# A change to a kernel

A Trainium2 kernel in raw Bass. Each change is traced through the code before it is run; then its result is given, and at the end why.

## The inputs

From the reference program:

~~~python
D_MODEL = 1024
BATCH = 1
SEQ = 512
DEPTH = 2
DEC_BATCH = 1
DEC_SEQ = 512
PAST_LEN = 128
GRID_W = 64
HEAD_DIM = 64
EPS = 1e-6
ATTN_HEADS = 8
ATTN_KV_HEADS = 2
Q_BLOCK = 128
ROPE_THETA = 10000.0
GLA_HEADS = 4
GLA_RANK = 16
GLA_TAU = 16.0
GLA_CHUNK = 64
MLSTM_HEADS = 4
MLSTM_CHUNK = 64
ATTN_W = ATTN_HEADS * HEAD_DIM
KV_W = ATTN_KV_HEADS * HEAD_DIM
GLA_W = GLA_HEADS * HEAD_DIM
MLSTM_W = MLSTM_HEADS * HEAD_DIM
MIX_W = ATTN_W + GLA_W + MLSTM_W
D_FF = 2816
CONV_WIDTH = 3
IN_SPLITS = (ATTN_W, KV_W, KV_W,
             GLA_W, GLA_W, GLA_W, GLA_W, 2 * GLA_RANK,
             MLSTM_W, MLSTM_W, MLSTM_W, MLSTM_W, 4 * MLSTM_HEADS)
IN_DIM = sum(IN_SPLITS)
kernel_name = "hybrid_bidir_encoder_heads"
_drawn_inputs = setup_inputs
def setup_inputs(seed: int = 0) -> dict:
    key = jax.random.key(seed)
    ks = jax.random.split(key, 20)
    f32 = jnp.float32
    nrm = lambda k, shape, scale: scale * jax.random.normal(k, shape, f32)
    gain = lambda k, shape: 1.0 + 0.02 * jax.random.normal(k, shape, f32)
    f_bias = jnp.linspace(3.0, 6.0, MLSTM_HEADS, dtype=f32)
    mlstm_gate_b = jnp.concatenate([nrm(ks[9], (DEPTH, 2, MLSTM_HEADS), 0.1),
                                    f_bias + nrm(ks[10], (DEPTH, 2, MLSTM_HEADS), 0.1)], axis=1)
    return {
        'x_prompt': jax.random.normal(ks[0], (BATCH, SEQ, D_MODEL), f32),
        'x_sample': jax.random.normal(ks[1], (DEC_BATCH, DEC_SEQ, D_MODEL), f32),
        'norm_mix_g': gain(ks[2], (DEPTH, D_MODEL)),
        'w_in': nrm(ks[3], (DEPTH, D_MODEL, IN_DIM), D_MODEL ** -0.5),
        'attn_qn_g': gain(ks[4], (DEPTH, HEAD_DIM)),
        'attn_kn_g': gain(ks[5], (DEPTH, HEAD_DIM)),
        'gla_gate_w2': nrm(ks[6], (DEPTH, 2, GLA_RANK, GLA_W), GLA_RANK ** -0.5),
        'gla_gate_b': nrm(ks[7], (DEPTH, 2, GLA_W), 0.1),
        'gla_norm_g': gain(ks[8], (DEPTH, HEAD_DIM)),
        'mlstm_gate_b': mlstm_gate_b,
        'mlstm_norm_g': gain(ks[11], (DEPTH, HEAD_DIM)),
        'w_out': nrm(ks[12], (DEPTH, MIX_W, D_MODEL), MIX_W ** -0.5),
        'norm_ffn_g': gain(ks[13], (DEPTH, D_MODEL)),
        'w_up': nrm(ks[14], (DEPTH, D_MODEL, 2 * D_FF), D_MODEL ** -0.5),
        'conv_w': nrm(ks[15], (DEPTH, CONV_WIDTH, 2 * D_FF), CONV_WIDTH ** -0.5),
        'conv_b': nrm(ks[16], (DEPTH, 2 * D_FF), 0.02),
        'w_down': nrm(ks[17], (DEPTH, D_FF, D_MODEL), D_FF ** -0.5),
    }
def setup_inputs(seed=0):
    import zlib
    import numpy as np
    out = dict(_drawn_inputs(seed))
    spreads = {}
    factors = {'attn_qn_g': 8.0,
     'attn_kn_g': 8.0,
     'gla_gate_b': 2.803,
     'gla_norm_g': 5.219,
     'mlstm_norm_g': 3.19,
     'norm_ffn_g': 2.768,
     'conv_b': 2.809}
    for name, (base, spread) in spreads.items():
        noise = np.random.default_rng([zlib.crc32(name.encode()), seed]).standard_normal(out[name].shape)
        drawn = base * np.exp(spread * noise) if base else spread * noise
        out[name] = jnp.asarray(drawn.astype(out[name].dtype))
    for name, factor in factors.items():
        out[name] = (out[name] * factor).astype(out[name].dtype)
    return out
~~~

## The kernel

This version passes the check below. Parts that the changes do not touch are left out, as marked.

~~~python
from contextlib import ExitStack
import numpy as np
import concourse.bass as bass
from concourse import mybir
from concourse.alu_op_type import AluOpType as ALU
F32 = mybir.dt.float32
F32R = mybir.dt.float32r
U32 = mybir.dt.uint32
ACT = mybir.ActivationFunctionType
AX_X = mybir.AxisListType.X
P = 128
DEPTH = 2
D = 1024
SEQ = 512
NSEQ = 2
T = NSEQ * SEQ
KT = D // P
TT = T // P
SB = SEQ // P
HD = 64
# ... lines 21 to 25 left out
N_ATT = NSEQ * AH * SB
GH = MH = 4
# ... lines 28 to 36 stand in the diff
UNIT = KT * P
AQ, AK, AV = 0, 512, 640
# ... lines 39 to 46 left out
RAW, SPLIT = 3, 4
# ... lines 48 to 53 left out
V_MIX, V_FFN, V_GLAN, V_MLN, V_GB, V_GBI, V_GBF = 0, 8, 16, 17, 18, 22, 23
NVEC = 24
def build(nc, x_in, w_units, w_ffn, vecs, w2p, qkg, convp, rope, gmask, chunkmask, lmask, sel,
          ident_in, x_out):
    ctx = ExitStack()
    with ctx:
        def fixed(name, shape, dt=F32):
            return ctx.enter_context(nc.sbuf_tensor(name, shape, dt))
        def region(size, specs):
            assert sum(int(np.prod(shape[1:])) * 4 + 31 & ~31 for _, shape, _ in specs) <= size, specs[0][0]
            with ExitStack() as phase:
                return [phase.enter_context(nc.sbuf_tensor(n, s, d)) for n, s, d in specs]
        W_BYTES = 2 * SPLIT * UNIT * 4
        H_BYTES = 2 * KT * T * 4
        Q_BYTES = 4 * (2 * 4 * T + TT * (768 + 3 * 256 + MH * (HD + 1)) + T)
        ident = fixed("ident", [P, P])
        ones = fixed("ones", [P, P])
        eps = fixed("eps", [P, 1])
        vec = fixed("vec", [P, NVEC])
        gam = fixed("gam", [P, 2, P], U32)
        cmask = fixed("cmask", [P, SEQ])
        raw = fixed("raw", [P, RAW, UNIT])
# ... lines 76 to 106 stand in the diff
            ("selr", [RROWS, 2 * MH, P], F32R), ("mmask", [P, 2, P], F32),
# ... lines 108 to 114 stand in the diff
        (qkM, qkG, tokA, gv, gg, vaug, co, small) = region(Q_BYTES, [
            ("qkM", [P, 4, T], F32), ("qkG", [P, 4, T], F32), ("tokA", [P, TT, 768], F32),
            ("gv", [P, TT, 256], F32), ("gg", [P, TT, 256], F32),
            ("vaug", [P, TT, MH, HD + 1], F32), ("co", [P, TT, 256], F32),
            ("small", [P, T], F32)])
        (ropec, ropes, tabc, tabs, t1, t2, qkgain, ssq, rqk) = region(4 * KT * T, [
# ... lines 121 to 131 left out
        ps = ctx.enter_context(nc.psum_tensor("ps", [P, 8, 512], F32))
# ... lines 133 to 139 left out
        def msem(name):
            s = sem(name)
            mixers_only.append(s)
            return s
# ... lines 144 to 157 left out
        raw_full = [msem(f"raw_full{i}") for i in range(RAW)]
        hi_ready, lo_ready, unit_used = msem("hi_ready"), msem("lo_ready"), msem("unit_used")
        proj_ready, act_evac, dve_evac = msem("proj_ready"), msem("act_evac"), msem("dve_evac")
        att_consts = msem("att_consts")
        qk_sums, qk_rms, rot_ready = msem("qk_sums"), msem("qk_rms"), msem("rot_ready")
        qk_hi, qk_lo, qkT_psum = msem("qk_hi"), msem("qk_lo"), msem("qkT_psum")
        qkT_act, qkT_dve = msem("qkT_act"), msem("qkT_dve")
# ... lines 165 to 171 stand in the diff
        ktil_psum, ktok_ready, aL_ready = msem("ktil_psum"), msem("ktok_ready"), msem("aL_ready")
        kv_psum, state_ready = msem("kv_psum"), msem("state_ready")
        gat_psum, gat_ready = msem("gat_psum"), msem("gat_ready")
        go_psum, go_evac = msem("go_psum"), msem("go_evac")
        gsq_ready, gss_ready, grms_ready = msem("gsq_ready"), msem("gss_ready"), msem("grms_ready")
        gsig_ready, gla_done = msem("gsig_ready"), msem("gla_done")
        ml_consts, yf_ready, fl_ready = msem("ml_consts"), msem("yf_ready"), msem("fl_ready")
        rc_ready, ct_psum, ct_ready = msem("rc_ready"), msem("ct_psum"), msem("ct_ready")
        qk_psum, rb_psum, mr_ready = msem("qk_psum"), msem("rb_psum"), msem("mr_ready")
        dt_ready, wt_ready, num_psum = msem("dt_ready"), msem("wt_ready"), msem("num_psum")
        sel_ready, R_split = msem("sel_ready"), msem("R_split")
        R_hi = msem("R_hi")
        stk_hi, stk_lo = msem("stk_hi"), msem("stk_lo")
        heads_gated, ml_evac = msem("heads_gated"), msem("ml_evac")
        msq_ready, mss_ready, mrms_ready = msem("msq_ready"), msem("mss_ready"), msem("mrms_ready")
        msig_ready, ml_done = msem("msig_ready"), msem("ml_done")
        mix_psum, mixh_ready, mixl_ready = msem("mix_psum"), msem("mixh_ready"), msem("mixl_ready")
# ... lines 189 to 238 left out
        def _(sp):
# ... lines 240 to 243 left out
            for k in range(KT):
                sp.wait_ge(x_loaded[k], 16)
                sp.dma_start(x_out[:, k, :], x[:, k, :]).then_inc(x_stored, 16)
            with sp.Fori(0, DEPTH) as l:
                sp.dma_start(vec[:], vecs[l]).then_inc(vec_loaded, 16)
                def load_unit(n):
                    if n >= RAW:
                        sp.wait_ge(lo_ready, n - RAW + 1)
                    sp.dma_start(raw[:, n % RAW, :], w_units[l, n]).then_inc(raw_full[n % RAW], 16)
# ... lines 253 to 256 left out
                sp.wait_ge(x_stored, l * (16 * KT) + 16 * KT)
                sp.wait_ge(h_ready, NSEQ * KT)
                sp.dma_start(ropec[:], rope[0]).then_inc(att_consts, 16)
                sp.dma_start(ropes[:], rope[1]).then_inc(att_consts, 16)
                sp.dma_start(qkgain[:], qkg[l]).then_inc(att_consts, 16)
                for n in range(6, N_IN + RAW):
# ... lines 263 to 269 stand in the diff
                load_unit(N_IN + RAW)
                load_unit(N_IN + RAW + 1)
                sp.dma_start(x[:], x_out).then_inc(reloaded, 16)
                for n in range(N_IN + RAW + 2, N_UNITS):
                    load_unit(n)
                sp.wait_ge(mix_psum, 2 * TT)
                sp.dma_start(convs[:], convp[l]).then_inc(conv_loaded, 16)
                def load_ffn(j):
                    for kind in range(3):
                        if isinstance(j, int) and j == 0:
                            sp.wait_ge(lo_ready, N_UNITS)
                        else:
                            sp.wait_ge(f_lo[kind], j)
                        sp.dma_start(raw[:, kind, :], w_ffn[l, j, kind]).then_inc(f_full[kind], 16)
                load_ffn(0)
                sp.wait_ge(f_used[0], 1)
# ... lines 286 to 300 left out
        def _(pe):
# ... lines 302 to 316 left out
            with pe.Fori(0, DEPTH) as l:
# ... lines 318 to 324 left out
                for c in range(len(TOK_COLS)):
                    pe.wait_ge(lo_ready, 2 * c + 2)
                    slot = 2 * c % SPLIT
                    for tt in range(TT):
                        e = c * TT + tt
                        bank_free(e)
                        for k in range(KT):
                            if c == 0 and tt % SB == 0:
                                pe.wait_ge(h_ready, tt // SB * KT + k + 1)
                            tok = slice(tt * P, (tt + 1) * P)
# ... lines 335 to 341 left out
                for u in range(N_TOK, N_IN):
                    pe.wait_ge(lo_ready, u + 1)
                    for s in range(NSEQ):
                        e = E_TOK + 2 * (u - N_TOK) + s
                        bank_free(e)
                        tok = slice(s * SEQ, (s + 1) * SEQ)
# ... lines 348 to 355 left out
                def gate_inputs(d, j, bank):
                    pe.matmul(ps[:, bank, :], w2s[:, d, j // 2 * P:(j // 2 + 1) * P],
                              small[:, j % 2 * SEQ:(j % 2 + 1) * SEQ], start=True, stop=True).then_inc(z_psum, 1)
                for tt in range(TT):
# ... lines 360 to 363 left out
                    for b in range(3):
                        for i in range(4):
                            src = (qd[:, tt % 2, 4 * b + i, :, :] if b < 2 else kd[:, tt % 2, i // 2, i % 2, :, :])
                            tr = pe.transpose(ps[:, tt % 2 * 3 + b, i * P:(i + 1) * P],
                                              src.rearrange("p r d -> p (r d)").bitcast(F32), ident[:])
# ... lines 369 to 379 stand in the diff
                        if i == 0:
                            pe.wait_ge(qkT_act, 2 * TT)
# ... lines 382 to 385 left out
                        keys = slice(s * SEQ, (s + 1) * SEQ)
                        pe.matmul(ps[:, 3 + i % 3, :], q, ks[:, 1, h // 4, keys], start=True, stop=False)
                        pe.matmul(ps[:, 3 + i % 3, :], q, ks[:, 0, h // 4, keys], start=False,
                                  stop=True).then_inc(sc_ready, 1)
                    if 2 <= i < N_ATT + 2:
# ... lines 391 to 397 stand in the diff
                            tr = pe.transpose(ps[:, 6 + v % 2, kt * P:(kt + 1) * P],
                                              prob[:, v % 3, kt * P:(kt + 1) * P], ident[:])
# ... lines 400 to 437 left out
                def scores(d, i):
# ... lines 439 to 442 left out
                    tok = slice(tt * P, (tt + 1) * P)
# ... lines 444 to 448 left out
                def output_tile(d, i):
# ... lines 450 to 454 left out
                    pe.wait_ge(state_ready, d * (NCH - 1) + min(NCH - 1, 4 * (i // 2) + 3))
                    pe.wait_ge(gat_ready, n + 1)
                    if n >= 1:
                        pe.wait_ge(go_evac, n)
                    for h in range(GH):
# ... lines 460 to 464 left out
                        for r in range(4):
                            c = step_of(d, tt % SB * 4 + r)
                            t0 = tt * P + r * CH
                            mm = pe.matmul(ps[r * CH:(r + 1) * CH, bank, cols],
# ... lines 469 to 476 stand in the diff
                for d in range(2):
                    if d == 1:
                        pe.wait_ge(go_evac, TT)
                        pe.wait_ge(gx_used, 16)
# ... lines 481 to 488 stand in the diff
                            if TILES_AFTER[i] == c:
# ... lines 490 to 492 left out
                        if d == 0 and c == KEYS_AT:
                            pe.wait_ge(go_evac, KEY_TILES)
                            state_keys(1, 0)
# ... lines 496 to 502 stand in the diff
                    for tt in range(TT):
# ... lines 504 to 509 left out
                def row_terms(w):
                    s, h, tok, _, _ = head_rows(w)
# ... lines 512 to 552 left out
                for o in range(KT):
# ... lines 554 to 557 left out
                    for s in range(NSEQ):
                        if o == 0:
                            pe.wait_ge(mixl_ready, 3 * SB * (s + 1))
                        tok = slice(s * SEQ, (s + 1) * SEQ)
# ... lines 562 to 614 left out
        def _(act):
# ... lines 616 to 627 left out
            with act.Fori(0, DEPTH) as l:
                chain = [0]
                def link(ins):
                    chain[0] += 1
                    ins.then_inc(act_chain, 1)
                    act.wait_ge(act_chain, chain[0])
# ... lines 634 to 678 left out
                for tt in range(TT + 1):
                    if tt < TT:
# ... lines 681 to 684 left out
                        act.activation(kd[:, tt % 2, 0, :, :, :],
                                       tokA[:, tt, AK:AV].rearrange("p (g d) -> p g d", g=KVH).unsqueeze(2)
                                       .to_broadcast([P, KVH, 2, HD]), ACT.Copy).then_inc(qk_hi, 1)
                    if tt >= 1:
                        u = tt - 1
                        tok = slice(u * P, (u + 1) * P)
                        for b, dst in ((0, qs[:, 0:4, tok]), (2, ks[:, :, :, tok].rearrange("p r g t -> p (r g) t"))):
                            act.wait_ge(qkT_psum, 3 * u + b + 1)
# ... lines 693 to 702 stand in the diff
                        act.wait_ge(nmx_ready, i + 1)
                        if i >= 3:
# ... lines 705 to 721 stand in the diff
                        if v >= 2:
                            act.wait_ge(ao_psum, v - 1)
                        act.activation(pT[:, 1, :, :].rearrange("p k q -> p (k q)"), ps[:, 7, :], ACT.Copy)\
# ... lines 725 to 743 stand in the diff
                        last = CH - 1 if d == 0 else 0
                        act.activation(aL[:, d, ht, :], Gs[d][:, ht, :].rearrange("p (c t) -> p c t", t=CH)[:, :, last],
                                       ACT.Exp, scale=1.0 / GLA_TAU).then_inc(aL_ready, 1)
                        for m, (src, sc) in enumerate(((Gs[d][:, ht, :], 1), (dml[:], 1), (dml[:], 1), (dml[:], -1))):
# ... lines 748 to 751 left out
                                act.wait_ge(gx_used, n - 1)
# ... lines 753 to 758 stand in the diff
                act.wait_ge(yf_ready, 1)
                link(act.activation(fl[:], yf[:], ACT.Abs))
                link(act.activation(fl[:], fl[:], ACT.Exp, scale=-1.0))
# ... lines 762 to 778 stand in the diff
                    s, h, tok, rows, other = head_rows(w)
                    if w >= 2:
                        act.wait_ge(qk_psum, SB * (w - 1))
                    q, k = qkM[rows, h // 2, tok], qkM[rows, 2 + h // 2, tok]
# ... lines 783 to 790 stand in the diff
                act.wait_ge(ct_psum, 2)
                act.activation(EM[:], ps[:, 1, 0:TT * GROWS].rearrange("p (t r) -> p t r", t=TT), ACT.Exp,
                               scale=-1.0).then_inc(ct_ready, 1)
                act.wait_ge(ct_ready, 2)
                for w in range(N_ML):
# ... lines 796 to 801 left out
                    bias = lambda d, i: CT[:, s * SB + i, 32 * d + h:32 * d + h + 1]
# ... lines 803 to 822 left out
                for tt in range(TT):
                    tok = slice(tt * P, (tt + 1) * P)
# ... lines 825 to 889 left out
        def _(dve):
# ... lines 891 to 894 left out
            def add_squares(k, ready, used, count=0):
                dve.wait_ge(ready, count + k + 1)
                if k == 0:
                    ins = dve.tensor_copy(sqsum[:], sq[:, 0, :])
                else:
                    dve.wait_ge(used, count + k)
                    ins = dve.tensor_tensor(sqsum[:], sqsum[:], sq[:, k % 2, :], ALU.add)
# ... lines 902 to 914 left out
            with dve.Fori(0, DEPTH) as l:
                chain = [0]
                def link(ins):
                    chain[0] += 1
                    ins.then_inc(dve_chain, 1)
                    dve.wait_ge(dve_chain, chain[0])
# ... lines 921 to 925 left out
                def norm(n, gain, units):
                    if n == 1:
                        diagonals(rms_ready, 1, rinv_ready, diag_ready)
                    for s in range(NSEQ):
                        if n == 1:
                            dve.wait_ge(rinv_spread, s + 1)
                        tok = slice(s * SEQ, (s + 1) * SEQ)
# ... lines 933 to 1032 left out
                for i in range(N_ATT + 3):
# ... lines 1034 to 1037 left out
                    if 2 <= i < N_ATT + 2:
                        v = i - 2
                        if v % 2 == 0:
                            dve.wait_ge(pT_psum, v + 1)
                            if v >= 2:
                                dve.wait_ge(ao_psum, v - 1)
                            dve.tensor_copy(pT[:, 0, :, :].rearrange("p k q -> p (k q)"), ps[:, 6, :])\
# ... lines 1045 to 1058 stand in the diff
                        if i % 2:
                            ins.then_inc(cum_ready, 1)
                        else:
                            link(ins)
                    if i >= 3:
# ... lines 1064 to 1066 left out
                        dve.tensor_scalar(tokA[:, s * SB + qt, h * HD:(h + 1) * HD], ps[:, v % 3, 0:HD],
                                          rinvp[:, v:v + 1], None, ALU.mult).then_inc(ao_done, 1)
# ... lines 1069 to 1091 stand in the diff
                    gc = Gs[d][:, ht, :].rearrange("p (c t) -> p c t", t=CH)
                    dv = dml[:].rearrange("p (c t) -> p c t", t=CH)
                    shape = [P, NSEQ * NCH, CH]
                    if what == 0:
                        if r >= 1:
                            dve.wait_ge(gx_ready, 4 * r)
                        ins = dve.tensor_tensor(dv, gc[:, :, last:last + 1].to_broadcast(shape), gc, ALU.subtract)
                    else:
                        dve.wait_ge(gx_ready, 4 * r + 2)
                        ins = dve.tensor_tensor(dv, gc, gc[:, :, mid:mid + 1].to_broadcast(shape), ALU.subtract)
                    ins.then_inc(dml_ready, 1)
                def scaled(d, ht, m):
                    r = d * 2 + ht
                    n = 4 * r + m
                    q, k = qkG[:, ht, :], qkG[:, 2 + ht, :]
                    dst, src = ((qtil[d][:, ht, :], q), (ktil[:], k), (qhat[d][:, ht, :], q), (khat[d][:, ht, :], k))[m]
                    dve.wait_ge(gx_ready, n + 1)
                    if m == 1 and r >= 1:
                        dve.wait_ge(ktil_psum, 2 * r)
# ... lines 1111 to 1130 stand in the diff
                        decay_from(1, 1, 1)
                    elif c == KEYS_AT + 3:
                        scaled(1, 1, 2)
                    elif c == KEYS_AT + 4:
                        scaled(1, 1, 3)
                def mlstm_gates(c):
                    if c == 0:
# ... lines 1138 to 1140 left out
                        dve.tensor_scalar(yf[:], small[64:64 + GROWS, :], vec[64:64 + GROWS, V_GBF:V_GBF + 1], None,
                                          ALU.add).then_inc(yf_ready, 1)
# ... lines 1143 to 1153 left out
                    elif c < 13:
                        d, s, running_max = (c - 5) // 4, (c - 5) // 2 % 2, (c - 5) % 2
                        rows, tok = slice(32 * d, 32 * d + MH), slice(s * SEQ, (s + 1) * SEQ)
                        rev = slice(None, None, -1) if d else slice(None)
# ... lines 1158 to 1165 left out
                    else:
                        dve.tensor_tensor(Cr[:], ri[:], Fc[:], ALU.subtract).then_inc(rc_ready, 1)
# ... lines 1168 to 1176 left out
                def take_output(d, i):
                    dve.wait_ge(go_psum, d * TT + i + 1)
                    got = ps[:, 4:6, 0:2 * HD].rearrange("p r (q d) -> p r q d", q=2)
                    acc = oacc[:, tile_of(d, i), :].rearrange("p (q r d) -> p r q d", q=2, r=2)
                    if d == 0:
                        dve.tensor_copy(acc, got).then_inc(go_evac, 1)
# ... lines 1183 to 1188 stand in the diff
                    scaled(0, ht, 1)
                    decay_from(0, ht, 1)
                    scaled(0, ht, 2)
                    scaled(0, ht, 3)
                for d in range(2):
# ... lines 1194 to 1197 left out
                    for c in range(NCH - 1):
                        ci = step_of(d, c)
                        n = d * (NCH - 1) + c
                        decay = aL[:, d, :, :].rearrange("p h (s c) -> p s h c", s=NSEQ)[:, :, :, ci:ci + 1]
                        link(dve.tensor_tensor(gtmp[:].rearrange("p (s h e) -> p s h e", s=2, h=2), st[:, c, :, :, :],
                                               decay.to_broadcast([P, NSEQ, 2, HD]), ALU.mult))
                        dve.wait_ge(kv_psum, n + 1)
                        dve.tensor_tensor(st[:, c + 1, :, :, :].rearrange("p s h e -> p (s h e)"), gtmp[:],
# ... lines 1206 to 1212 stand in the diff
                                if i + 1 < TT:
# ... lines 1214 to 1235 stand in the diff
                def stack_lo(w):
                    s, h, tok, rows, other = head_rows(w)
                    q, k = qkM[rows, h // 2, tok], qkM[rows, 2 + h // 2, tok]
                    qh, kh = qh2[rows, w % 2, :].bitcast(F32), ks2[rows, w % 2, :].bitcast(F32)
                    dve.wait_ge(stk_hi, 3 * (w + 1))
# ... lines 1241 to 1247 stand in the diff
                    dve.wait_ge(num_psum, w + 1)
                    link(dve.tensor_copy(dn[:].unsqueeze(3), num[:, :, :, HD:HD + 1]))
                    link(dve.scalar_tensor_tensor(rc[:], dn[:], -1.0, dn[:], ALU.mult, ALU.max))
# ... lines 1251 to 1253 left out
                    dve.tensor_tensor(t12[:], num[:, :, :, 0:HD], rc[:].unsqueeze(3).to_broadcast([P, 2, SB, HD]),
                                      ALU.mult).then_inc(ml_evac, 1)
# ... lines 1256 to 1258 left out
                    dve.wait_ge(msig_ready, 1)
                    link(dve.tensor_tensor(cs, cs, hs[:], ALU.mult))
                for w in range(N_ML):
                    for d in range(2):
# ... lines 1263 to 1265 left out
                        dve.tensor_tensor(mR[:, d, :].rearrange("p (j t) -> p j t", j=SB),
                                          ps[:, 4 + d, :].rearrange("p (j t) -> p j t", j=SB),
# ... lines 1268 to 1273 stand in the diff
                        dve.wait_ge(qk_psum, SB * w + i + 1)
                        for d in range(2):
                            lo, hi = fwd_or_bwd_range(d, i)
                            dve.wait_ge(dt_ready, 2 * SB * w + 2 * i + d + 1)
                            D_t = Dts[w % 2][:, d, i, lo:hi]
# ... lines 1279 to 1284 stand in the diff
                    dve.tensor_reduce(mss[:, 0, hb * 16:(hb + 1) * 16],
                                      Dt0[:, hb, 0:2, :].rearrange("p a b -> p (a b)").rearrange("p (a d) -> p a d", d=HD),
                                      AX_X, ALU.add).then_inc(mss_ready, 1)
                dve.wait_ge(mrms_ready, 1)
                link(dve.reciprocal(mss[:, 0, :], mss[:, 1, :]))
# ... lines 1290 to 1294 left out
                for tt in range(TT):
                    tok = slice(tt * P, (tt + 1) * P)
                    bank = 4 + tt % 2 * 2
                    dve.wait_ge(mixh_ready, 3 * tt + 1)
                    dve.tensor_tensor(hl[:, 0:4, tok], ps[:, bank, :].rearrange("p (i t) -> p i t", i=4),
                                      hh[:, 0:4, tok].bitcast(F32), ALU.subtract).then_inc(mixl_ready, 1)
# ... lines 1301 to 1441 left out
~~~

## The check

Each version is built for the chip and then run in the instruction-level simulator with its race detector on. The run must end, and the outputs must be finite and agree with the reference within bounds. A version can fail by a data race, a semaphore race, a deadlock, NaN or inf, wrong values, a read of memory that it has not written, or a refusal by the build. The simulator fills memory that was never written with NaN and refuses most reads of bytes that still belong to an earlier tile.

## Change 1, to the kernel above

~~~diff
--- before.py
+++ after.py
@@ -28,9 +28,9 @@
 GLA_TAU = 16.0
 DFF = 2816
 FT = DFF // P
-TILES_AFTER = (4, 5, 7, 9, 11, 13, 14, 14)
-Z_AFTER = (1, 4)
-KEYS_AT = 7
+TILES_AFTER = (2, 3, 6, 7, 10, 11, 14, 14)
+Z_AFTER = (0, 2, 4, 6)
+KEYS_AT = 4
 KEY_TILES = sum(c <= KEYS_AT for c in TILES_AFTER)
 CH = 32
 NCH = SEQ // CH
@@ -76,31 +76,30 @@
         with ExitStack() as w_region:
             whi = w_region.enter_context(nc.sbuf_tensor("whi", [P, SPLIT, KT, P], F32R))
             wlo = w_region.enter_context(nc.sbuf_tensor("wlo", [P, SPLIT, KT, P], F32R))
-        st, oacc, ktok0 = region(W_BYTES, [
-            ("states", [P, NCH, NSEQ, 2, HD], F32), ("oacc", [P, TT, 256], F32), ("ktok0", [P, TT, 256], F32)])
-        qd, kd, G0, e0, w2s = region(W_BYTES, [
+        st, ktok0, oacc = region(W_BYTES, [
+            ("states", [P, NCH, NSEQ, 2, HD], F32), ("ktok0", [P, TT, 256], F32), ("oacc", [P, TT, 256], F32)])
+        qd, kd, G0, G1, w2s = region(W_BYTES, [
             ("qd", [P, 2, AH, 2, HD], F32R), ("kd", [P, 2, 2, KVH, 2, HD], F32R),
-            ("G0", [P, 2, T], F32), ("e0", [P, 2, T], F32), ("w2s", [P, 2, 256], F32)])
-        Dt1, qh2, ql2, ks2 = region(W_BYTES, [
-            ("Dt1", [P, 2, SB, SEQ], F32), ("qh2", [P, 2, SEQ], F32R), ("ql2", [P, 2, SEQ], F32R),
-            ("ks2", [P, 2, SEQ], F32R)])
+            ("G0", [P, 2, T], F32), ("G1", [P, 2, T], F32), ("w2s", [P, 2, 256], F32)])
+        e0, = region(W_BYTES, [("e0", [P, 2, T], F32)])
+        Dt1, qh2, ql2 = region(W_BYTES, [
+            ("Dt1", [P, 2, SB, SEQ], F32), ("qh2", [P, 2, SEQ], F32R), ("ql2", [P, 2, SEQ], F32R)])
         w_hold = ctx.enter_context(nc.sbuf_tensor("w_region", [P, W_BYTES // 4], F32))
         hh, hl = region(H_BYTES, [("hh", [P, KT, T], F32R), ("hl", [P, KT, T], F32R)])
         (qs, ks, prob, pT, nmx, rsum, rinvp) = region(H_BYTES, [
             ("qs", [P, AH, T], F32R), ("ks", [P, 2, KVH, T], F32R),
             ("prob", [P, 3, SEQ], F32), ("pT", [P, 2, SB, P], F32),
             ("nmx", [P, 64], F32), ("rsum", [P, 64], F32), ("rinvp", [P, 64], F32)])
-        (G, gx, dml, ktil, qhat0, khat0, qtil0, qtil1, attT, aL, gss,
-         gtmp) = region(H_BYTES, [
+        (G, gx, dml, ktil, qhat0, khat0, qtil0, qtil1, attT, aL,
+         gtmp, gss) = region(H_BYTES, [
             ("G", [P, 2, T], F32), ("gx", [P, 2, T], F32), ("dml", [P, T], F32), ("ktil", [P, T], F32),
             ("qhat0", [P, 2, T], F32), ("khat0", [P, 2, T], F32),
             ("qtil0", [P, 2, T], F32), ("qtil1", [P, 2, T], F32), ("attT", [P, 2, 2, 2, P], F32),
             ("aL", [P, 2, 2, NSEQ * NCH], F32),
-            ("gss", [P, 2, TT * GH], F32), ("gtmp", [P, 256], F32)])
-        ee = qtil1[:].rearrange("p a (b t) -> p (a b) t", b=2)
+            ("gtmp", [P, 256], F32), ("gss", [P, 2, TT * GH], F32)])
         Gs = (G0, G)
         (yf, ri, fl, Fc, mm_rows, Rs, selr, mmask, CT, EM, mR, Dt0, rc, dn, t12, hs,
-         mss) = region(H_BYTES, [
+         mss, ks2) = region(H_BYTES, [
             ("yf", [GROWS, T], F32), ("ri", [GROWS, T], F32),
             ("fl", [GROWS, T], F32), ("Fc", [GROWS, T], F32), ("mm_rows", [GROWS, T], F32),
             ("Rs", [RROWS, T], F32R),
@@ -108,7 +107,8 @@
             ("CT", [P, TT, GROWS], F32), ("EM", [P, TT, GROWS], F32),
             ("mR", [P, 2, SEQ], F32), ("Dt0", [P, 2, SB, SEQ], F32),
             ("rc", [P, 2, SB], F32), ("dn", [P, 2, SB], F32), ("t12", [P, 2, SB, HD], F32),
-            ("hs", [P, SB, HD], F32), ("mss", [P, 2, TT * MH], F32)])
+            ("hs", [P, SB, HD], F32), ("mss", [P, 2, TT * MH], F32),
+            ("ks2", [P, 2, SEQ], F32R)])
         Rr, Cr = yf, ri
         sels = mR[0:RROWS, :, :].rearrange("p a (b c) -> p (a b) c", c=P)
         h_hold = ctx.enter_context(nc.sbuf_tensor("h_region", [P, H_BYTES // 4], F32))
@@ -165,7 +165,7 @@
         sc_ready, nmx_ready, prob_ready = msem("sc_ready"), msem("nmx_ready"), msem("prob_ready")
         pT_psum, pT_even, pT_odd = msem("pT_psum"), msem("pT_even"), msem("pT_odd")
         ao_psum, ao_done = msem("ao_psum"), msem("ao_done")
-        z_taken, z_abs, ln0_ready = msem("z_taken"), msem("z_abs"), msem("ln0_ready")
+        z_taken, z_abs = msem("z_taken"), msem("z_abs")
         gla_consts, z_psum, ln_ready = msem("gla_consts"), msem("z_psum"), msem("ln_ready")
         la_ready, cum_ready, dml_ready = msem("la_ready"), msem("cum_ready"), msem("dml_ready")
         gx_ready, gx_used = msem("gx_ready"), msem("gx_used")
@@ -263,7 +263,7 @@
                     load_unit(n)
                 sp.wait_ge(proj_ready, E_ALL)
                 sp.dma_start(w2s[:], w2p[l]).then_inc(gla_consts, 16)
-                sp.wait_ge(gla_done, 1)
+                sp.wait_ge(go_evac, 2 * TT)
                 sp.dma_start(sels[:], sel).then_inc(ml_consts, 16)
                 sp.dma_start(mmask[:], lmask).then_inc(ml_consts, 16)
                 sp.wait_ge(ml_done, 1)
@@ -369,11 +369,11 @@
                         tr.then_inc(qkT_psum, 1)
                     if tt in Z_AFTER:
                         pe.wait_ge(gla_consts, 16)
-                        j = 2 * Z_AFTER.index(tt)
-                        if j:
-                            pe.wait_ge(z_taken, 2)
-                        gate_inputs(0, j, 6)
-                        gate_inputs(0, j + 1, 7)
+                        n = Z_AFTER.index(tt)
+                        if n:
+                            pe.wait_ge(z_taken, 2 * n)
+                        gate_inputs(n // 2, n % 2 * 2, 6)
+                        gate_inputs(n // 2, n % 2 * 2 + 1, 7)
                 for i in range(N_ATT + 3):
                     if i < N_ATT:
                         s, h, qt = i // (AH * SB), i // SB % AH, i % SB
@@ -391,7 +391,7 @@
                         v = i - 2
                         pe.wait_ge(prob_ready, v + 1)
                         if v == 0:
-                            pe.wait_ge(z_taken, 4)
+                            pe.wait_ge(z_taken, 8)
                         if v >= 2:
                             pe.wait_ge((pT_even, pT_odd)[v % 2], v // 2)
                         for kt in range(SB):
@@ -469,8 +469,6 @@
                                            qtil[d][half, h // 2, t0:t0 + CH], st[half, c, s, h // 2, :],
                                            start=False, stop=True, skip_group_check=True)
                     mm.then_inc(go_psum, 1)
-                for j in range(4):
-                    gate_inputs(1, j, j)
                 state_keys(0, 0)
                 state_keys(0, 1)
                 pe.wait_ge(ktok_ready, 4)
@@ -481,8 +479,7 @@
                         pe.wait_ge(ktok_ready, 8)
                     for c in range(NCH - 1):
                         chunk_states(d, c)
-                        if c == 3:
-                            pe.wait_ge(la_ready, 4)
+                        if c == 0:
                             pe.wait_ge(gx_used, 8)
                             scores(d, 0)
                         for i in range(TT):
@@ -496,7 +493,7 @@
                     if d == 0:
                         pe.wait_ge(go_evac, TT)
                         state_keys(1, 1)
-                pe.wait_ge(gla_done, 1)
+                pe.wait_ge(go_evac, 2 * TT)
                 pe.wait_ge(ml_consts, 32)
                 pe.wait_ge(rc_ready, 1)
                 for i, src in enumerate((Cr, mm_rows)):
@@ -693,10 +690,11 @@
                             act.activation(dst, ps[:, u % 2 * 3 + b, :].rearrange("p (h t) -> p h t", h=4),
                                            ACT.Copy).then_inc(qkT_act, 1)
                         if u in Z_AFTER:
-                            for j in (2 * Z_AFTER.index(u), 2 * Z_AFTER.index(u) + 1):
-                                act.wait_ge(z_psum, j + 1)
-                                b0 = V_GB + j // 2
-                                act.activation(G0[:, j // 2, j % 2 * SEQ:(j % 2 + 1) * SEQ], ps[:, 6 + j % 2, :],
+                            for n in (2 * Z_AFTER.index(u), 2 * Z_AFTER.index(u) + 1):
+                                act.wait_ge(z_psum, n + 1)
+                                d, ht = n // 4, n // 2 % 2
+                                b0 = V_GB + 2 * d + ht
+                                act.activation((G0, G1)[d][:, ht, n % 2 * SEQ:(n % 2 + 1) * SEQ], ps[:, 6 + n % 2, :],
                                                ACT.Identity, bias=vec[:, b0:b0 + 1]).then_inc(z_taken, 1)
                 for i in range(N_ATT + 2):
                     if i < N_ATT:
@@ -705,17 +703,19 @@
                             act.wait_ge(pT_psum, i - 2)
                         act.activation(prob[:, i % 3, :], ps[:, 3 + i % 3, :], ACT.Exp, bias=nmx[:, i:i + 1],
                                        accum_out=rsum[:, i:i + 1]).then_inc(prob_ready, 1)
-                    if i == 6:
-                        act.wait_ge(z_taken, 4)
+                    d, z = i // 20, (G0, G1)[min(i // 20, 1)]
                     for ht in range(2):
-                        if i == 6:
-                            act.activation(e0[:, ht, :], G0[:, ht, :], ACT.Abs).then_inc(z_abs, 1)
-                        elif i == 10:
-                            act.wait_ge(z_abs, ht + 1)
+                        if i % 20 == 6 and d < 2:
+                            act.wait_ge(z_taken, 8)
+                            if d == 1:
+                                act.wait_ge(la_ready, 2)
+                            act.activation(e0[:, ht, :], z[:, ht, :], ACT.Abs).then_inc(z_abs, 1)
+                        elif i % 20 == 10 and d < 2:
+                            act.wait_ge(z_abs, 4 * d + ht + 1)
                             act.activation(e0[:, ht, :], e0[:, ht, :], ACT.Exp, scale=-1.0).then_inc(z_abs, 1)
-                        elif i == 14:
-                            act.wait_ge(z_abs, 3 + ht)
-                            act.activation(e0[:, ht, :], e0[:, ht, :], ACT.Ln, bias=ones[:, 0:1]).then_inc(ln0_ready, 1)
+                        elif i % 20 == 14 and d < 2:
+                            act.wait_ge(z_abs, 4 * d + 3 + ht)
+                            act.activation(e0[:, ht, :], e0[:, ht, :], ACT.Ln, bias=ones[:, 0:1]).then_inc(ln_ready, 1)
                     v = i - 2
                     if v >= 0 and v % 2 == 1:
                         act.wait_ge(pT_psum, v + 1)
@@ -725,19 +725,6 @@
                            .then_inc(pT_odd, 1)
                 act.wait_ge(ao_done, N_ATT)
                 for d in range(2):
-                    if d == 1:
-                        for j in range(4):
-                            act.wait_ge(z_psum, 4 + j + 1)
-                            b0 = V_GB + 2 + j // 2
-                            ins = act.activation(ee[:, j, :], ps[:, j, :], ACT.Abs, bias=vec[:, b0:b0 + 1])
-                        link(ins)
-                        for hb in range(2):
-                            e = ee[:, 2 * hb:2 * hb + 2, :]
-                            ins = act.activation(e, e, ACT.Exp, scale=-1.0)
-                        link(ins)
-                        for hb in range(2):
-                            e = ee[:, 2 * hb:2 * hb + 2, :]
-                            act.activation(e, e, ACT.Ln, bias=ones[:, 0:1]).then_inc(ln_ready, 1)
                     for ht in range(2):
                         r = d * 2 + ht
                         act.wait_ge(cum_ready, r + 1)
@@ -753,6 +740,7 @@
                             act.activation(gx[:, m % 2, :], src, ACT.Exp, scale=sc / GLA_TAU).then_inc(gx_ready, 1)
                         for b in range(2):
                             act.wait_ge(ktil_psum, 2 * r + b + 1)
+                            act.wait_ge(cum_ready, 4)
                             act.activation(ktok[d][:, 4 * b:4 * b + 4, ht * P:(ht + 1) * P],
                                            ps[:, 4 + b, :].rearrange("p (i c) -> p i c", i=4), ACT.Copy)\
                                .then_inc(ktok_ready, 1)
@@ -762,17 +750,12 @@
                 act.activation(fl[:], fl[:], ACT.Ln, bias=ones[0:GROWS, 0:1]).then_inc(fl_ready, 1)
                 act.wait_ge(rc_ready, 1)
                 act.activation(Rs[0:GROWS, :], Rr[:], ACT.Copy).then_inc(R_hi, 1)
+                act.activation(gg[:], gg[:], ACT.Silu).then_inc(gsig_ready, 1)
+                act.activation(co[:], co[:], ACT.Sigmoid).then_inc(msig_ready, 1)
                 act.wait_ge(go_evac, 2 * TT)
                 for hb in range(2):
                     act.activation(gx[:, hb, :].rearrange("p (t c) -> p t c", t=4), oacc[:, 4 * hb:4 * hb + 4, :],
                                    ACT.Square, scale=HD ** -0.5).then_inc(gsq_ready, 1)
-                act.wait_ge(gss_ready, 2)
-                act.activation(gss[:, 1, :], gss[:, 0, :], ACT.Sqrt, bias=eps[:], scale=1.0 / HD)\
-                   .then_inc(grms_ready, 1)
-                for hb in range(2):
-                    act.activation(gx[:, hb, :].rearrange("p (t c) -> p t c", t=4), gg[:, 4 * hb:4 * hb + 4, :],
-                                   ACT.Sigmoid).then_inc(gsig_ready, 1)
-                act.activation(co[:], co[:], ACT.Sigmoid).then_inc(msig_ready, 1)
                 act.wait_ge(ml_consts, 32)
                 act.activation(selr[:], sels, ACT.Copy).then_inc(sel_ready, 1)
                 def stack_hi(w):
@@ -783,8 +766,10 @@
                     act.activation(qh2[rows, w % 2, :], q, ACT.Copy).then_inc(stk_hi, 1)
                     act.activation(ks2[rows, w % 2, :], k, ACT.Copy).then_inc(stk_hi, 1)
                     act.activation(qh2[other, w % 2, :], q, ACT.Copy).then_inc(stk_hi, 1)
-                act.wait_ge(gla_done, 1)
                 stack_hi(0)
+                act.wait_ge(gss_ready, 2)
+                act.activation(gss[:, 1, :], gss[:, 0, :], ACT.Sqrt, bias=eps[:], scale=1.0 / HD)\
+                   .then_inc(grms_ready, 1)
                 act.wait_ge(ct_psum, 1)
                 act.activation(CT[:], ps[:, 0, 0:TT * GROWS].rearrange("p (t r) -> p t r", t=TT), ACT.Copy)\
                    .then_inc(ct_ready, 1)
@@ -1045,14 +1030,15 @@
                                .then_inc(pT_even, 1)
                         dve.wait_ge(prob_ready, v + 1)
                         link(dve.reciprocal(rinvp[:, v:v + 1], rsum[:, v:v + 1]))
-                    if i in (10, 11):
-                        ht = i - 10
-                        dve.wait_ge(z_abs, ht + 1)
-                        link(dve.tensor_scalar(G0[:, ht, :], G0[:, ht, :], 0.0, None, ALU.min))
-                    elif i in (18, 19):
-                        ht = i - 18
-                        dve.wait_ge(ln0_ready, ht + 1)
-                        link(dve.tensor_tensor(G0[:, ht, :], G0[:, ht, :], e0[:, ht, :], ALU.subtract))
+                    if i in (10, 11, 30, 31):
+                        d, ht, z = i // 20, i % 2, (G0, G1)[i // 20]
+                        dve.wait_ge(z_abs, 4 * d + ht + 1)
+                        link(dve.tensor_scalar(z[:, ht, :], z[:, ht, :], 0.0, None, ALU.min))
+                    elif i in (18, 19, 38, 39):
+                        d, ht, z = i // 20, i % 2, (G0, G1)[i // 20]
+                        dve.wait_ge(ln_ready, 2 * d + ht + 1)
+                        dve.tensor_tensor(z[:, ht, :], z[:, ht, :], e0[:, ht, :], ALU.subtract).then_inc(la_ready, 1)
+                        dve.wait_ge(la_ready, 2 * d + ht + 1)
                     elif 20 <= i < 24:
                         gq = G0[:, (i - 20) // 2, i % 2 * SEQ:(i % 2 + 1) * SEQ]
                         ins = dve.tensor_tensor_scan(gq, cmask[:], gq, 0.0, ALU.mult, ALU.add)
@@ -1069,23 +1055,17 @@
                 dve.wait_ge(ao_done, N_ATT)
                 dve.wait_ge(gla_consts, 16)
                 link(dve.memset(attT[:], 0.0))
-                def log_decay(j):
-                    rev = slice(None, None, -1)
-                    gs = G[:, j // 2, j % 2 * SEQ:(j % 2 + 1) * SEQ]
-                    b0 = V_GB + 2 + j // 2
-                    dve.wait_ge(ln_ready, j // 2 + 1)
-                    link(dve.tensor_scalar(gs, ps[:, j, :], vec[:, b0:b0 + 1], 0.0, ALU.add, ALU.min))
-                    dve.tensor_tensor(gs, gs, ee[:, j, :], ALU.subtract).then_inc(la_ready, 1)
-                    dve.wait_ge(la_ready, j + 1)
-                    if j % 2:
+                def backward_decays():
+                    for ht in range(2):
                         for s in range(NSEQ):
-                            gq = G[:, j // 2, s * SEQ:(s + 1) * SEQ][:, rev]
-                            ins = dve.tensor_tensor_scan(gq, cmask[:], gq, 0.0, ALU.mult, ALU.add)
+                            tok = slice(s * SEQ, (s + 1) * SEQ)
+                            ins = dve.tensor_tensor_scan(G[:, ht, tok][:, ::-1], cmask[:], G1[:, ht, tok][:, ::-1], 0.0,
+                                                         ALU.mult, ALU.add)
                             if s == 0:
                                 link(ins)
                             else:
                                 ins.then_inc(cum_ready, 1)
-                                dve.wait_ge(cum_ready, 2 + j // 2 + 1)
+                                dve.wait_ge(cum_ready, 2 + ht + 1)
                 def decay_from(d, ht, what):
                     r = d * 2 + ht
                     mid, last = (CH // 2 - 1, CH - 1) if d == 0 else (CH // 2, 0)
@@ -1111,20 +1091,18 @@
                     dve.tensor_tensor(dst, src, gx[:, m % 2, :], ALU.mult).then_inc(gx_used, 1)
                     dve.wait_ge(gx_used, n + 1)
                 def backward_gates(c):
-                    if c < 4:
-                        log_decay(c)
-                    elif c == 4:
+                    if c == 0:
                         decay_from(1, 0, 0)
                         scaled(1, 0, 0)
-                    elif c == 5:
+                    elif c == 1:
                         scaled(1, 0, 1)
                         decay_from(1, 0, 1)
-                    elif c == 6:
+                    elif c == 2:
                         scaled(1, 0, 2)
-                    elif c == 7:
+                    elif c == 3:
                         scaled(1, 0, 3)
                         decay_from(1, 1, 0)
-                    elif c == 8:
+                    elif c == KEYS_AT + 1:
                         scaled(1, 1, 0)
                     elif c == KEYS_AT + 2:
                         scaled(1, 1, 1)
@@ -1183,6 +1161,7 @@
                     else:
                         dve.tensor_tensor(acc, acc, got, ALU.add).then_inc(go_evac, 1)
                 dve.wait_ge(cum_ready, 2)
+                backward_decays()
                 for ht in range(2):
                     decay_from(0, ht, 0)
                     scaled(0, ht, 0)
@@ -1206,7 +1185,7 @@
                                           ps[:, 6 + n % 2, 0:256], ALU.add).then_inc(state_ready, 1)
                         dve.wait_ge(state_ready, n + 1)
                         (backward_gates, mlstm_gates)[d](c)
-                        if c == 4:
+                        if c == 1:
                             mask_scores(d, 0)
                         for i in range(TT):
                             if TILES_AFTER[i] == c:
@@ -1214,22 +1193,6 @@
                                     mask_scores(d, i + 1)
                                 take_output(d, i)
                     dve.wait_ge(go_evac, (d + 1) * TT)
-                for hb in range(2):
-                    dve.wait_ge(gsq_ready, hb + 1)
-                    dve.tensor_reduce(gss[:, 0, hb * 16:(hb + 1) * 16],
-                                      gx[:, hb, :].rearrange("p (a d) -> p a d", d=HD), AX_X, ALU.add)\
-                       .then_inc(gss_ready, 1)
-                dve.wait_ge(grms_ready, 1)
-                link(dve.reciprocal(gss[:, 0, :], gss[:, 1, :]))
-                link(dve.tensor_scalar(gss[:, 0, :], gss[:, 0, :], HD ** -0.5, None, ALU.mult))
-                oa = oacc[:].rearrange("p t (h d) -> p (t h) d", d=HD)
-                link(dve.tensor_tensor(oa, oa, gss[:, 0, :].unsqueeze(2).to_broadcast([P, TT * GH, HD]), ALU.mult))
-                dve.wait_ge(gsig_ready, 2)
-                flat = "p t c -> p (t c)"
-                link(dve.tensor_tensor(oacc[:].rearrange(flat), oacc[:].rearrange(flat), gg[:].rearrange(flat), ALU.mult))
-                dve.tensor_tensor(gg[:].rearrange(flat), oacc[:].rearrange(flat), gx[:].rearrange("p a b -> p (a b)"),
-                                  ALU.mult).then_inc(gla_done, 1)
-                dve.wait_ge(gla_done, 1)
                 dve.wait_ge(R_hi, 1)
                 dve.wait_ge(rc_ready, 1)
                 dve.tensor_tensor(Rs[64:RROWS, :], Rr[:], Rs[0:GROWS, :].bitcast(F32), ALU.subtract).then_inc(R_split, 1)
@@ -1241,7 +1204,22 @@
                     dve.tensor_tensor(ql2[rows, w % 2, :], q, qh, ALU.subtract).then_inc(stk_lo, 1)
                     dve.tensor_tensor(ql2[other, w % 2, :], q, qh, ALU.subtract).then_inc(stk_lo, 1)
                     dve.tensor_tensor(ks2[other, w % 2, :], k, kh, ALU.subtract).then_inc(stk_lo, 1)
+                def gla_norm():
+                    oa = oacc[:].rearrange("p t (h d) -> p (t h) d", d=HD)
+                    link(dve.tensor_tensor(oa, oa, gss[:, 0, :].unsqueeze(2).to_broadcast([P, TT * GH, HD]), ALU.mult))
+                    flat = "p t c -> p (t c)"
+                    dve.tensor_tensor(gg[:].rearrange(flat), oacc[:].rearrange(flat), gg[:].rearrange(flat),
+                                      ALU.mult).then_inc(gla_done, 1)
+                for hb in range(2):
+                    dve.wait_ge(gsq_ready, hb + 1)
+                    dve.tensor_reduce(gss[:, 0, hb * 16:(hb + 1) * 16],
+                                      gx[:, hb, :].rearrange("p (a d) -> p a d", d=HD), AX_X, ALU.add)\
+                       .then_inc(gss_ready, 1)
                 stack_lo(0)
+                dve.wait_ge(grms_ready, 1)
+                link(dve.reciprocal(gss[:, 0, :], gss[:, 1, :]))
+                link(dve.tensor_scalar(gss[:, 0, :], gss[:, 0, :], HD ** -0.5, None, ALU.mult))
+                dve.wait_ge(gsig_ready, 1)
                 def normalise(w):
                     s, h = w // MH, w % MH
                     num = ps[:, 6:8, 0:SB * (HD + 1)].rearrange("p d (j e) -> p d j e", j=SB)
@@ -1268,6 +1246,8 @@
                                           mmask[:, d:d + 1, :].to_broadcast([P, SB, P]), ALU.add).then_inc(mr_ready, 1)
                     if w + 1 < N_ML:
                         stack_lo(w + 1)
+                    if w == 0:
+                        gla_norm()
                     if w >= 1:
                         normalise(w - 1)
                     for i in range(SB):
@@ -1279,6 +1259,7 @@
                             dve.scalar_tensor_tensor(D_t, ps[:, i, lo:hi], HD ** -0.5, D_t, ALU.mult,
                                                      ALU.mult).then_inc(wt_ready, 1)
                 normalise(N_ML - 1)
+                dve.wait_ge(gla_done, 1)
                 dve.sem_inc(heads_gated, 1)
                 for hb in range(2):
                     dve.wait_ge(msq_ready, hb + 1)
~~~

### Trace

1. The diff, in order.
 - Schedule constants: `TILES_AFTER`, `Z_AFTER` with four entries, `KEYS_AT` 4.
 - W overlay: `st, ktok0, oacc` reordered; `G1` added; `e0` becomes its own view; `ks2` leaves.
 - H overlay: `gtmp` before `gss`; `ee` removed; `ks2` appended to the mLSTM set.
 - Semaphores: `ln0_ready` removed, `ln_ready` covers both directions. SP and PE wait `go_evac` 2*TT in place of `gla_done`.
 - PE: eight gate inputs into banks 6 and 7 during the transposes; `z_taken` 8; the first scores issue at c==0.
 - ACT: z copies into `G0`/`G1`; Abs/Exp/Ln at i=6, 10, 14 and 26, 30, 34; a new `cum_ready` 4 wait before the `ktok` copies; Silu in place on `gg`; `stack_hi(0)` and Sqrt moved.
 - DVE: min/subtract at i=10, 11, 18, 19 and 30, 31, 38, 39; `backward_decays`; `backward_gates` renumbered; the norm split, with `gla_norm` at w==0.

2. W layout by hand, per partition; each view starts at the region base and W_BYTES is 32768. First set: `st` is 16*2*2*64*4 = 16384, so 0..16384; `ktok0` 8192, so 16384..24576; `oacc` 24576..32768. Second set: `qd` 0..8192; `kd` 8192..12288; `G0` 12288..20480; `G1` 20480..28672; `w2s` 28672..30720. `e0` is 0..8192. Third set: `Dt1` 0..16384, `qh2` 16384..20480, `ql2` 20480..24576. Before the change `ktok0` lay at 24576..32768, clear of `G0`.

3. Does `e0` overwrite `qd` while PE reads it? ACT first writes `e0` at i=6. At u=7 it has waited `qkT_psum, 3 * u + b + 1` with b=2, which is 24, the last transpose group. That line closes it.

4. Gate inputs: tt=0 gives n=0, d=0, ht 0, z_psum 1, 2. tt=2 waits `z_taken` 2. tt=4 gives n=2, direction 1, waits 4. tt=6 waits 6. ACT's n runs 0..7 with d=n//4, ht=n//2%2, matching PE's `gate_inputs(n // 2, n % 2 * 2, ...)`. Banks 6 and 7 are disjoint from the transpose banks 0..5, and `z_taken` 8 guards bank 6 for attention. Closed.

5. Counts in attention: `z_abs` goes 1, 2 (Abs), 3, 4 (Exp), then 5..8 for d=1. ACT waits 4d+ht+1 and 4d+3+ht, which fit. At i=26 ACT rewrites `e0` after `la_ready` 2, posted by DVE at i=18, 19, which waits `ln_ready` 2 from i=14. No cycle. `la_ready` 3, 4 come at i=38, 39.

6. `backward_decays` reads `G1` and writes `G` at H 0..8192, over `qs`. DVE has waited `ao_done` N_ATT, and those outputs follow all score matmuls. It posts `cum_ready` 3 and 4. ACT waits 4 before a `ktok` copy, so the `G1` bytes at 20480..24576 are free. That closes the `G1` part only.

7. What of the other half of `ktok0`? Bytes 16384..20480 are `G0[:, 1, :]`, since 12288 + 4096 = 16384. Tile tt of `ktok0` begins at 16384 + 1024*tt, so tiles 0..3 lie exactly on the ht=1 forward cumulative decay. Who still reads it when ACT writes?

8. ACT, d=0, ht=0, r=0: after the four exps it waits `ktil_psum` 1 and `cum_ready` 4, then runs `act.activation(ktok[d][:, 4 * b:4 * b + 4, ht * P:(ht + 1) * P], ...)`. With b=0 this writes the first 512 bytes of each 1024 in 16384..20480, provided `ktok[0]` is `ktok0`; the tuple's line is left out, but the name, shape and new wait agree with it. ACT then enters ht=1 and reads `Gs[d][:, ht, :]`, that is `G0[:, 1, :]`, for `aL` and for m=0. Those decays have been replaced by keys: times 0..127, 256..383, 512..639 and 768..895 of ht=1.

9. Does DVE also meet this? DVE runs `decay_from(0, 0, 0)`, scaled 0, scaled 1, `decay_from(0, 0, 1)`, scaled 2, scaled 3, and only then `decay_from(0, 1, 0)`, which waits `gx_ready` 4 and reads `gc = Gs[d][:, ht, :]`, again bytes 16384..20480. ACT's copy of b=0 needs `ktil_psum` 1, which PE's key transposes give once scaled m=1 of r=0 is done. Nothing makes ACT wait for `dml_ready` 3 or 4 before the copy; ACT reaches the ht=1 exps only after both copies. `cum_ready` 4 is posted before any forward `decay_from`. In the other direction `gx_ready` 4 precedes the copy in ACT's stream, so it does not order DVE's read behind it either.

10. The second read, `decay_from(0, 1, 1)`, waits `gx_ready` 6, which ACT posts after the copies, so it always sees overwritten bytes. The first read is unordered in both directions with ACT's write. The engines are independent streams, and the Trainium skill's overview calls unsynchronised concurrent access to the same memory a real hazard. So there is an SBUF race between DVE's read and ACT's write, followed by wrong values.

11. Remaining places. H layout of the mLSTM set: Dt0 ends well below `gss`, and with GROWS near 36 `ks2` falls at about 55872..59968, over `qtil1` and `attT`. `stack_hi(0)` follows `act.wait_ge(go_evac, 2 * TT)`, after the last output tile, so those are free. `gss` at 62976 is above every mLSTM tile.

12. `gx` (8192..16384) shares with `fl` and `Fc`; Square follows the `rc_ready` wait. `oacc` at 24576..32768 stays clear of `Dt1`, `qh2` and `ql2`, so the later `gla_norm` keeps its input. Its multiplication is linked, and `gla_done` is waited before `heads_gated`. Silu on `gg` is elementwise in place and posts `gsig_ready` 1, which DVE waits for.

13. Output tiles: tiles 0, 1 need state 3 (c=2), 2, 3 need 7 (c=6), 4, 5 need 11 (c=10), 6, 7 need 15 (c=14); the constants 2, 3, 6, 7, 10, 11, 14, 14 satisfy this. `KEY_TILES` is 2 and DVE takes both by c=3. `scaled(1, 1, 1)` at c=6 waits `ktil_psum` 6, posted at c=4. No cycle shows.

14. Weighing: the `ktok0` move places ACT's first key evacuation on the live ht=1 half of `G0`. The unordered pair, DVE's `decay_from(0, 1, 0)` read against ACT's copy, exists on every schedule, and a detector that follows semaphore order should report it before any output is compared. Wrong values from ACT's own later reads are the runner-up. The forecast is a data race.

Verdict before the run: it fails with a data race (chance of passing: 5 in 100).

### Result

The version failed with a data race.

~~~text
RaceCondition: Single-core race (core 0)
READ(G0) without proper synchronization with prior op WRITE(ktok0) which is Activation instruction #240, but this READ is only synchronized with Activation instructions through #237.
Prior Instruction I-6288 : ACT Activation wait:S[cum_ready]>=4 out=[dt.float32@ktok0_set:[[2048, 128], [256, 4], [1, 128]]] in=[dt.float32@ps_set+2048:[[4096, 128], [1, 512]], 0, 1, 0] func=ActivationFunctionType.Copy  update:S[ktok_ready]++1
Current Instruction I-6293 : ACT Activation wait:S[cum_ready]>=2 out=[dt.float32@aL_set+32:[[128, 128], [1, 32]]] in=[dt.float32@G0_set+1055:[[2048, 128], [32, 32]], 0, 0.0625, 0] func=ActivationFunctionType.Exp  update:S[aL_ready]++1
~~~

## Trying a fix

Step 8 found this: I-6288 is its b=0 write into `ktok0`, waiting `cum_ready` 4, and I-6293 its `aL` read at `G0_set+1055`, the ht=1 half. The first key copy must miss that half. Swapping G0 and G1 does this and keeps `oacc` clear of `qh2`.

~~~diff
--- before.py
+++ after.py
@@ -79,7 +79,7 @@
         st, ktok0, oacc = region(W_BYTES, [
             ("states", [P, NCH, NSEQ, 2, HD], F32), ("ktok0", [P, TT, 256], F32), ("oacc", [P, TT, 256], F32)])
-        qd, kd, G0, G1, w2s = region(W_BYTES, [
+        qd, kd, G1, G0, w2s = region(W_BYTES, [
             ("qd", [P, 2, AH, 2, HD], F32R), ("kd", [P, 2, 2, KVH, 2, HD], F32R),
-            ("G0", [P, 2, T], F32), ("G1", [P, 2, T], F32), ("w2s", [P, 2, 256], F32)])
+            ("G1", [P, 2, T], F32), ("G0", [P, 2, T], F32), ("w2s", [P, 2, 256], F32)])
         e0, = region(W_BYTES, [("e0", [P, 2, T], F32)])
         Dt1, qh2, ql2 = region(W_BYTES, [
~~~

`ktok0` now covers `G1` ht=1, read before `cum_ready` 4, and `G0` ht=0, whose reads precede ACT's copies, given the likely `dml_ready` wait before m=2. `G0` ht=1 moves to 24576..28672 under `oacc`, first written after `gx_ready` 8. `st` meets only `G1` ht=0, already scanned. The total is unchanged at 30720. The left-out waits on banks 4 and 5, and the moved norm, could hide a second fault; a pass is likelier. Chance of passing: 77 in 100.

The patched version passed the check.

The pass confirms that the swap cures the fault, with no added wait and nothing of the change given up; the patched version was not run on a chip. The order through `dml_ready` before m=2 rests on left-out lines, as the forecast said. "`st` meets only `G1` ht=0" is false: `st` spans 0..16384 and also overlies `qd`, `kd` and `e0`. The printed code shows no other place to mend.

## Why change 1 failed

The deciding rule is lifetime in the code: bytes still to be read may not be overwritten. It follows from the overlay, where one set of bytes serves several tiles. Before the change `ktok0` at 24576..32768 lay clear of `G0`. A completion wait between the write and the read would quiet only the report of that pair. It would leave the decays destroyed, so a chip would compute from the wrong bytes too (not run).

The trace in hindsight. Steps 7 and 8 decided it.

Step 14 misplaces the reported pair. It names "DVE's `decay_from(0, 1, 0)` read against ACT's copy" and treats "Wrong values from ACT's own later reads" as the runner-up; the message reports ACT's own later read as the race. Same overlap, different reader. The DVE race of step 9 follows from the printed waits but no run reported it.

Step 8 assumed `ktok[0]` is `ktok0` from a left-out line; the message confirms it. Step 11 took GROWS near 36, also left out. The patched version leaves those H tiles unchanged, and its pass settles for the simulator that they and the schedule counts of step 13 hold.

To carry over. When overlaid tiles are reordered, compute byte ranges of each view and list every later read of the old tenant on all engines, including later trips of the writer's own loop; a wait added for one old tenant does not cover the other half of the new tile.
